# A change to a kernel

A Trainium2 kernel in Tile. Each change is traced through the code before it is run; then its result is given, and at the end why.

## The inputs

From the reference program:

~~~python
D_MODEL = 1024
BATCH = 1
SEQ = 256
DEPTH = 2
GRID_W = 64
CTX_LEN = 256
DN_HEADS = 4
DN_HEAD_DIM = 128
DN_WIDTH = DN_HEADS * DN_HEAD_DIM
DN_CONV = 3
DN_CHUNK = 64
SC_WIDTH = 512
SC_CONV = 3
NA_HEADS = 8
NA_HEAD_DIM = 64
NA_WIDTH = NA_HEADS * NA_HEAD_DIM
NA_WIN_R = 8
NA_WIN_C = 16
NA_QBLK_C = 16
NA_KBLK_C = 32
D_FF = 2816
FFN_CONV = 3
N_BRANCH = 3
ROPE_BASE = 10000.0
EPS = 1e-6
IN_SPLITS = (3 * DN_WIDTH, DN_WIDTH, 2 * DN_HEADS, 2 * DN_HEADS, 3 * SC_WIDTH, 3 * NA_WIDTH, N_BRANCH * D_MODEL)
N_IN = sum(IN_SPLITS)
kernel_name = 'hybrid_dit_gdn_shortconv_natten_convffn'
_drawn_inputs = setup_inputs
def setup_inputs(seed: int = 0) -> dict:
    key = jax.random.key(seed)
    ks = jax.random.split(key, 24)
    f32 = jnp.float32
    nrm = lambda k, shape, s: jax.random.normal(k, shape, f32) * s
    dt = jnp.exp(jax.random.uniform(ks[11], (DEPTH, 2, DN_HEADS), f32, math.log(1e-3), math.log(1e-1)))
    return {
        'x': nrm(ks[0], (BATCH, SEQ, D_MODEL), 1.0),
        'c': nrm(ks[1], (BATCH, D_MODEL), 1.0),
        'ctx': nrm(ks[2], (BATCH, CTX_LEN, D_MODEL), 1.0),
        'c_ctx': nrm(ks[3], (D_MODEL,), 1.0),
        'norm1_g': 1.0 + nrm(ks[4], (DEPTH, D_MODEL), 0.02),
        'norm2_g': 1.0 + nrm(ks[5], (DEPTH, D_MODEL), 0.02),
        'w_ada': nrm(ks[6], (DEPTH, D_MODEL, 6 * D_MODEL), 0.5 * D_MODEL ** -0.5),
        'b_ada': nrm(ks[7], (DEPTH, 6 * D_MODEL), 0.01),
        'w_in': nrm(ks[8], (DEPTH, D_MODEL, N_IN), D_MODEL ** -0.5),
        'dn_conv_w': nrm(ks[9], (DEPTH, DN_CONV, 3 * DN_WIDTH), DN_CONV ** -0.5),
        'dn_a_log': jnp.log(jax.random.uniform(ks[10], (DEPTH, 2, DN_HEADS), f32, 1.0, 16.0)),
        'dn_dt_bias': dt + jnp.log(-jnp.expm1(-dt)),
        'dn_norm_g': 1.0 + nrm(ks[12], (DEPTH, DN_HEAD_DIM), 0.02),
        'sc_conv_w': nrm(ks[13], (DEPTH, SC_CONV, SC_WIDTH), SC_CONV ** -0.5),
        'na_rpb': nrm(ks[14], (DEPTH, NA_HEADS, 2 * NA_WIN_R - 1, 2 * NA_WIN_C - 1), 0.1),
        'w_pa': nrm(ks[15], (DEPTH, DN_WIDTH, D_MODEL), DN_WIDTH ** -0.5),
        'w_pb': nrm(ks[16], (DEPTH, SC_WIDTH, D_MODEL), SC_WIDTH ** -0.5),
        'w_pc': nrm(ks[17], (DEPTH, NA_WIDTH, D_MODEL), NA_WIDTH ** -0.5),
        'w_o': nrm(ks[18], (DEPTH, D_MODEL, D_MODEL), D_MODEL ** -0.5),
        'w_up': nrm(ks[19], (DEPTH, D_MODEL, 2 * D_FF), D_MODEL ** -0.5),
        'ffn_conv_w': nrm(ks[20], (DEPTH, FFN_CONV, 2 * D_FF), FFN_CONV ** -0.5),
        'ffn_conv_b': nrm(ks[21], (DEPTH, 2 * D_FF), 0.01),
        'w_down': nrm(ks[22], (DEPTH, D_FF, D_MODEL), D_FF ** -0.5),
        'final_norm_g': 1.0 + nrm(ks[23], (D_MODEL,), 0.02),
    }
def setup_inputs(seed=0):
    import zlib
    import numpy as np
    out = dict(_drawn_inputs(seed))
    spreads = {}
    factors = {'norm1_g': 4.775,
     'norm2_g': 19.992,
     'b_ada': 3.095,
     'dn_norm_g': 63.229,
     'na_rpb': 200.0,
     'ffn_conv_b': 42.687,
     'final_norm_g': 22.92}
    for name, (base, spread) in spreads.items():
        noise = np.random.default_rng([zlib.crc32(name.encode()), seed]).standard_normal(out[name].shape)
        drawn = base * np.exp(spread * noise) if base else spread * noise
        out[name] = jnp.asarray(drawn.astype(out[name].dtype))
    for name, factor in factors.items():
        out[name] = (out[name] * factor).astype(out[name].dtype)
    return out
~~~

## The kernel

This version passes the check below. Parts that the changes do not touch are left out, as marked.

~~~python
from contextlib import ExitStack, nullcontext
import numpy as np
import concourse.bass as bass
import concourse.tile as tile
from concourse import mybir
from concourse._compat import with_exitstack
F32 = mybir.dt.float32
F32R = mybir.dt.float32r
AF = mybir.ActivationFunctionType
ALU = mybir.AluOpType
AX = mybir.AxisListType
PSUM = bass.MemoryType.PSUM
P = 128
D = 1024
KD = D // P
L = 2
T = 256
N2 = 2 * T
NH = 4
C = 64
NAH = 8
FT = 22
EPS = 1e-6
NEG = -1e30
_PAR = {}
_o = 0
for _n, _w in (("n1g", 8), ("n2g", 8), ("bada", 48), ("dnc", 36), ("scc", 12), ("fcw", 132), ("fcb", 44),
               ("dng", 1), ("dtb", 8), ("alog", 8), ("fng", 8)):
    _PAR[_n] = (_o, _o + _w)
    _o += _w
NPAR = _o
_CON = {}
_o = 0
for _n, _w in (("ident", 128), ("triS0", 128), ("triS1", 128), ("triI0", 128), ("triI1", 128), ("loc0", 64),
               ("loc1", 64), ("half", 2), ("sel", 32), ("one", 7), ("fold", 16), ("fold2", 8), ("cos", 256), ("sin", 256)):
    _CON[_n] = (_o, _o + _w)
    _o += _w
NCON = _o
TB = {"tmp": 3, "tg": 2}
WR, WS = 3, 4
YSP = (1, 0)
PRB = (3, 2)
NPX = 1
QW = (0, 0)
QX = 2
NT = (2, 2)
PINT = (1, 0)
TRK = (1, 1)
CUT = (((1, 1), (1, 1), (2, 1), (1, 2)), ((1, 1), (1, 1), (2, 2), (1, 1)))
GBK = (0,)
PRE = (12, 13, 14, 15, 20, 21)
ADS = (12, 7, 5)
ADH = 0
CTO, CTD = (2, 0), 1
NC0, NUP, HLE = 4, 2, 0
SQT, SQ0 = 4, 1
RQE, OTE, ATE, KDQ, KDC = (0, 0), 1, 0, 0, 0
BRO = (0, 1, 2)
SPIN = (0, 0)
FILL = ((3, 0, 0, 0), (0, 3, 2, 2))
AOF, AOE = 4, 0
UT = 0
QO = (0, 1)
LOE = ((0, 0, 3, 0), (4, 2, 3, 2))
PB = (3, 3, 2)
NQ, NK, NV, GK, GQ, GV, SCT, ZT, GT = 0, 4, 8, 12, 16, 20, 24, 36, 40
@with_exitstack
def trunk(ctx, tc, xin, cin, con, par, w_ad0, w_ada, w_in, w_ab, bias, w_p, w_o, w_up, w_dn, out, dbg=None):
    nc = tc.nc
    V, A, G, PE = nc.vector, nc.scalar, nc.gpsimd, nc.tensor
    RQ = [(V, G)[i] for i in RQE]
    st = ctx.enter_context(tc.tile_pool(name="st", bufs=1))
    wp = ctx.enter_context(tc.tile_pool(name="wp", bufs=2))
    pp = ctx.enter_context(tc.tile_pool(name="pp", bufs=PB[0], space=PSUM))
    pg = ctx.enter_context(tc.tile_pool(name="pg", bufs=PB[1], space=PSUM))
    pq = ctx.enter_context(tc.tile_pool(name="pq", bufs=PB[2], space=PSUM))
    cst = st.tile([P, NCON], F32, name="cst")
    G.dma_start(cst, con)
    pars = []
    for l in range(L):
        t = st.tile([P, NPAR], F32, name=f"par{l}")
        G.dma_start(t, par[l])
        pars.append(t)
    def K(name, a=None, b=None):
        s, e = _CON[name]
        return cst[:, s:e]
    ident = K("ident")
    halfc = K("half")
# ... lines 89 to 93 left out
    dummy = st.tile([P, 1], F32, name="dummy")
    epsc = st.tile([P, 1], F32, name="epsc")
    V.memset(epsc, EPS)
    nAs = [st.tile([P, 8], F32, name=f"nA{l}") for l in range(L)]
    def dump(name, ap):
        if dbg is not None and name in dbg:
            nc.sync.dma_start(dbg[name], ap)
    def tmp(name, tag="tmp"):
        return wp.tile([P, 512], F32, tag=tag, bufs=TB[tag], name=name)
    def pbank(name):
        return pp.tile([P, 512], F32, tag="pp", name=name)
    def gbank(name):
        return pg.tile([P, 512], F32, tag="pg", name=name)
    def abank(name):
        return pq.tile([P, 512], F32, tag="pq", name=name)
    def wraw(src, n, name):
        t = wp.tile([P, 1024], F32, tag="wraw", bufs=WR, name=name)
        nc.sync.dma_start(t[:, :n], src)
        return t[:, :n]
    def araw(src):
        t = wp.tile([P, 1024], F32, tag="araw", bufs=2, name="araw")
        nc.sync.dma_start(t, src)
        return t
    lo_n, lo_every, cuts = [0], [0], [(1, 1)]
    def wsplit(src, k, m=128, pool=None, bufs=WS, dst=None):
        raw = wraw(src.rearrange("p a b -> p (a b)"), k * m, "wr").rearrange("p (a b) -> p a b", b=m)
        pool = wp if pool is None else pool
        if dst is not None:
            hi, lo = dst
        else:
            hi = pool.tile([P, 8, 128], F32R, tag="whi", bufs=bufs, name="whi")[:, :k, :m]
            lo = pool.tile([P, 8, 128], F32R, tag="wlo", bufs=bufs, name="wlo")[:, :k, :m]
        lo_n[0] += 1
        E_ = G if lo_every[0] and lo_n[0] % lo_every[0] == 0 else V
        na, nb = cuts[0] if k == KD and m == P else (1, 1)
        for i in range(na):
            c = slice(i * k // na, (i + 1) * k // na)
            A.copy(hi[:, c], raw[:, c])
        for i in range(nb):
            c = slice(i * k // nb, (i + 1) * k // nb)
            E_.tensor_tensor(lo[:, c], raw[:, c], hi[:, c].bitcast(F32), ALU.subtract)
        return hi, lo
    def split(hi, lo, src):
        A.copy(hi, src)
        V.tensor_tensor(lo, src, hi.bitcast(F32), ALU.subtract)
    def mm3(ps, w, xh, xl, k, n, first, last):
        hi, lo = w
        for i in range(k):
            PE.matmul(ps, hi[:, i, :], xh[:, i, n], start=first and i == 0, stop=False)
            PE.matmul(ps, hi[:, i, :], xl[:, i, n], start=False, stop=False)
            mm = PE.matmul(ps, lo[:, i, :], xh[:, i, n], start=False, stop=last and i == k - 1)
        return mm
    ALLN, LAT = slice(0, N2), slice(T, N2)
    def left(name, l):
        return tc.tile_pool(name=f"{name}{l}", bufs=1, reuse_waits="tile")
    def right(name, l):
        return tc.tile_pool(name=f"{name}{l}", bufs=1, side="right", reuse_waits="tile")
    X0 = ExitStack()
    x = X0.enter_context(left("x0", 0)).tile([P, KD, N2], F32, name="x0")
    a0p = X0.enter_context(left("a0", 0))
    s0p = X0.enter_context(left("s0", 0))
    cc = st.tile([P, KD, 32], F32, name="cc")
    nc.sync.dma_start(cc, cin)
    A.activation(cc, cc, AF.Silu)
    mods = [st.tile([P, 2, 48], F32, name=f"mod{l}") for l in range(L)]
    def ada_first(q, pool):
        ps = abank("adaps")
        for k2 in range(4):
            r = pool.tile([P, 1024], F32, tag="a0", bufs=16, name="a0")
            nc.sync.dma_start(r, w_ad0[q, k2])
            for kk in range(2):
                k = 2 * k2 + kk
                for t in range(4):
                    c0 = kk * 512 + t * 128
                    PE.matmul(ps[32 * t : 32 * t + 32, :P], cc[:, k, :], r[:, c0 : c0 + P], start=k == 0, stop=k == KD - 1)
        yield
        row = tmp("adarow")
        kp = tc.keep_in_program_order
        kp(A.copy(row[:, :P], ps[:, :P]))
        pt = abank("adapt")
        kp(PE.matmul(pt[:, :8], row[:, :P], K("fold2"), start=True, stop=True))
        ptv = pt[:, :8].rearrange("p (a j i) -> p i a j", a=2, j=2)
        s0 = _PAR["bada"][0]
        part = lambda ap: ap.rearrange("p (a j) -> p a j", a=2)[:, :, 2 * q : 2 * q + 2]
        for i in range(2):
            kp(V.tensor_tensor(part(mods[0][:, i, 0:16]), ptv[:, i], part(pars[0][:, s0 : s0 + 16]), ALU.add))
        yield
    def ada_all():
        pairs = ((0, 1), (0, 2), (1, 0), (1, 1), (1, 2))
        steps = [(2 * (g - 1 if l == 0 else g + 2), k) for l, g in pairs for k in range(KD)]
        def load():
            if steps:
                g, k = steps.pop(0)
                return [araw(w_ada[g + a, k]) for a in range(2)]
        nxt = load()
        for l, g in pairs:
            ps = abank("adaps")
            for k in range(KD):
                yield
                for a in range(2):
                    for t in range(2):
                        c = 64 * a + 32 * t
                        PE.matmul(ps[c : c + 32, :], cc[:, k, :], nxt[a][:, t * 512 : t * 512 + 512], start=k == 0, stop=k == KD - 1)
                nxt = load()
            row = tmp("adarow")
            A.copy(row, ps)
            pt = abank("adapt")
            for b in range(4):
                PE.matmul(pt[:, 8 * b : 8 * b + 8], row[:, b * P : b * P + P], K("fold2"), start=True, stop=True)
            ptv = pt[:, :32].rearrange("p (b t i) -> p i t b", t=4, i=2)
            s0 = _PAR["bada"][0] + g * 16
            for i in range(2):
                V.tensor_tensor(mods[l][:, i, g * 16 : g * 16 + 16].rearrange("p (t b) -> p t b", b=4), ptv[:, i],
                                pars[l][:, s0 : s0 + 16].rearrange("p (t b) -> p t b", b=4), ALU.add)
        yield
    OTB = (pbank, gbank, abank)[OTE]
    ATC, KDE, NAX = (A.copy, V.tensor_copy, G.tensor_copy)[ATE], (V, G)[KDQ], 1
    KD2 = (A.copy, V.tensor_copy, G.tensor_copy)[KDC]
    ada_gen = ada_all()
    ada_at, ada_on = [0], []
    def ada_to(n):
        if not ada_on:
            ada_on.append(1)
            next(ada_gen)
        while ada_at[0] < n:
            next(ada_gen)
            ada_at[0] += 1
    st_n = [0]
    class Stat:
        def __init__(self, sa, n, cut=None):
            self.sa, self.n, self.w = sa, n, n.stop - n.start
            self.parts = [n]
            if cut is not None:
                m = (n.start + n.stop) // 2
                self.parts = [slice(m, n.stop), slice(n.start, m)]
            self.ps, self.sq = {}, {}
        def add(self, x, j, p=None):
            sa = self.sa
            t = self.n if p is None else self.parts[p]
            c = slice(t.start - self.n.start, t.stop - self.n.start)
            if j == 0:
                A.activation(sa[:, c], x[:, j, t], AF.Square)
                return
            if not p:
                self.sq[j] = tmp("sq")
            sq = self.sq[j]
            A.activation(sq[:, c], x[:, j, t], AF.Square)
            if j == (SQT if st_n[0] else SQ0):
                A.activation(dummy, sq[:, 0:1], AF.Sqrt)
            st_n[0] += j == KD - 1
            if j < KD - 1:
                V.tensor_tensor(sa[:, c], sa[:, c], sq[:, c], ALU.add)
            for q, m in enumerate(self.parts):
                if j < KD - 2 or p not in (None, q):
                    continue
                if j == KD - 2:
                    self.ps[q] = (gbank if q else abank)("stat")
                nt, b0 = (m.stop - m.start) // P, (m.start - self.n.start) // P
                for b in range(nt):
                    PE.matmul(self.ps[q][:, 0:nt], (sa, sq)[j - KD + 2][:, (b0 + b) * P : (b0 + b + 1) * P], one[:, 3 - b : 3 - b + nt],
                              start=j == KD - 2 and b == 0, stop=j == KD - 1 and b == nt - 1)
    def rstd_bc(stat, p):
        nt = (stat.parts[p].stop - stat.parts[p].start) // P
        sm = wp.tile([P, 16], F32, tag="nsm", bufs=1, name="nsm")
        A.activation(sm[:, 0:nt], stat.ps[p][:, 0:nt], AF.Sqrt, scale=1.0 / D, bias=epsc)
        V.reciprocal(sm[:, 4 : 4 + nt], sm[:, 0:nt])
        bank = gbank("nbc")
        for b in reversed(range(nt)):
            PE.transpose(bank[:, b * P : b * P + P], sm[:, 4 + b : 5 + b].to_broadcast([P, P]), ident)
        return bank
    class Norm:
        def __init__(self, stat, x, l, gname, sc_idx, sh_idx, hh, hl):
            self.stat, self.x, self.l, self.hh, self.hl = stat, x, l, hh, hl
            self.gs, self.sc, self.sh = _PAR[gname][0], sc_idx * 8, sh_idx * 8
            self.mc = wp.tile([P, 2, 8], F32, tag="mcol", bufs=2, name="mcol")
            self.bc, self.done = {}, 0
        def scales(self, j):
            for i in range(2):
                V.scalar_tensor_tensor(self.mc[:, i, j : j + 2], mods[self.l][:, i, self.sc + j : self.sc + j + 2], 1.0,
                                       pars[self.l][:, self.gs + j : self.gs + j + 2], ALU.add, ALU.mult)
        def rstd(self, p):
            self.bc[p] = rstd_bc(self.stat, p)
        def chunk(self, p, j):
            n, hx, x, hh, hl = self.stat.parts[p], tmp("hx"), self.x, self.hh, self.hl
            pieces = [n] if n.stop <= T or n.start >= T else [LAT, slice(0, T)]
            for tk in pieces:
                i = int(tk.start < T)
                a = slice(tk.start - n.start, tk.stop - n.start)
                hv = hx[:, a]
                sh = mods[self.l][:, i, self.sh + j : self.sh + j + 1]
                V.scalar_tensor_tensor(hv, x[:, j, tk], self.mc[:, i, j : j + 1], self.bc[p][:, a], ALU.mult, ALU.mult)
                A.activation(hh[:, j, tk], hv, AF.Identity, bias=sh)
                (G if HLE and j % HLE == 1 else V).scalar_tensor_tensor(hl[:, j, tk], hv, sh, hh[:, j, tk].bitcast(F32), ALU.add, ALU.subtract)
    def conv3(dst, ps, wc, nseg, b=None):
        pv = ps.rearrange("p (s t) -> p s t", t=T)[:, :nseg, :]
        if b is None:
            A.activation(dst, pv, AF.Copy, scale=wc(1))
        else:
            A.activation(dst, pv, AF.Identity, scale=wc(1), bias=b)
        V.scalar_tensor_tensor(dst[:, :, 1:T], pv[:, :, 0 : T - 1], wc(0), dst[:, :, 1:T], ALU.mult, ALU.add)
        V.scalar_tensor_tensor(dst[:, :, 0 : T - 1], pv[:, :, 1:T], wc(2), dst[:, :, 0 : T - 1], ALU.mult, ALU.add)
    def pcol(l, name, i):
        s, _ = _PAR[name]
        return pars[l][:, s + i : s + i + 1]
# ... lines 298 to 300 left out
    hh = hp.tile([P, KD, N2], F32R, name="hh")
    hl = hp.tile([P, KD, N2], F32R, name="hl")
    stat = Stat(a0p.tile([P, N2], F32, name="sa"), ALLN)
    for j in range(KD):
        stat.add(x, j)
    for l in range(L):
        last = l == L - 1
        NA_ = LAT if last else ALLN
        NW = NA_.stop - NA_.start
        N0 = NA_.start
        SQ = (1,) if last else (0, 1)
        ns = len(SQ)
        OW = slice(0, NW)
        pre = {}
        lo_every[0], cuts[0] = LOE[l][0], CUT[l][0]
        wab = tmp("wab", "tg")[:, : KD * 32].rearrange("p (a b) -> p a b", b=32).bitcast(F32R)
        adf = {}
        def before(q):
            if l == 0:
                if q == 0:
                    adf[0] = ada_first(0, a0p)
                    next(adf[0])
                next(adf[q])
                if q < 3:
                    adf[q + 1] = ada_first(q + 1, a0p)
                    next(adf[q + 1])
            if q == QW[l]:
                raw = wraw(w_ab[l].rearrange("p a b -> p (a b)"), KD * 16, "wr").rearrange("p (a b) -> p a b", b=16)
                A.copy(wab[:, :, 0:16], raw)
                V.tensor_tensor(wab[:, :, 16:32], raw, wab[:, :, 0:16].bitcast(F32), ALU.subtract)
                for i in range(NT[l]):
                    pre[GK + i] = wsplit(w_in[l, GK + i], KD)
            if q == QX and l == 0:
                for i in range(NT[l], NT[l] + NPX):
                    pre[PRE[i]] = wsplit(w_in[l, PRE[i]], KD, pool=s0p, bufs=NPX)
        first = {}
        def pin(mm, on):
            if on and PINT[l]:
                tc.keep_in_program_order(mm)
        ends = {}
        def ab_chunk(k, n):
            mms = [(hh, 32), (hl, 16)]
            for i, (x_, w) in enumerate(mms if k == 0 else mms[::-1]):
                mm = PE.matmul(first["ab"][:w, n], wab[:, k, :w], x_[:, k, n], start=k == 0 and w == 32, stop=k == KD - 1 and w == 32)
                pin(mm, i == 0)
            return mm
        def mm3_chunk(t, k, n):
            hi, lo = pre[t]
            for i, (a, b) in enumerate(((hi, hh), (hi, hl), (lo, hh))):
                mm = PE.matmul(first[t][:, n], a[:, k, :], b[:, k, n], start=k == 0 and i == 0, stop=k == KD - 1 and i == 2)
                pin(mm, i == 0)
            return mm
        def after(j, p, n):
            if j < 2 * QW[l]:
                return
            if not first:
                first["ab"] = pbank("pab")
# ... lines 358 to 360 left out
            if TRK[l]:
                todo = [(t, k) for k in range(0 if j == 2 * QW[l] else j, j + 1) for t in ts]
            else:
                todo = [(t, k) for t in ts for k in range(KD)] if j == KD - 1 else []
            for t, k in todo:
                with tc.issue_after(ends[t, p - 1].ins) if p and k == 0 else nullcontext():
                    ends[t, p] = ab_chunk(k, n) if t == "ab" else mm3_chunk(t, k, n)
            if l == 1 and p == len(stat.parts) - 1:
                ada_to(16 + sum(ADS[:2]) + (j + 1) * ADS[2] // KD)
        if l == 0:
            norm = Norm(stat, x, l, "n1g", 1, 0, hh, hl)
        for p, n in enumerate(stat.parts):
            norm.rstd(p) if p not in norm.bc else None
            for j in range(KD):
                if j % 2 == 0 and p == 0:
                    before(j // 2)
                    if j >= norm.done:
# ... lines 378 to 384 left out
        def proj(ti, n, name="prj", bank=pbank):
            if ti in first:
                return first.pop(ti)
            w = pre.pop(ti) if ti in pre else wsplit(w_in[l, ti], KD)
            ps = bank(name)
            mm3(ps[:, : n.stop - n.start], w, hh, hl, KD, n, True, True)
            return ps
        RX = ExitStack()
        rp = RX.enter_context(left("r", l))
        q_ = rp.tile([P, NH, NW], F32, name="q_")
        y_b = rp.tile([P, 4, NW], F32, name="y_b")
        ktok = rp.tile([P, 2, 2, NH, P], F32, name="ktok")
        KX = ExitStack()
        k_ = KX.enter_context(left("kx", l)).tile([P, NH, N2], F32, name="k_")
        GX = ExitStack()
        gv = GX.enter_context(left("gv", l))
        v_ = gv.tile([P, NH, N2], F32, name="v_")
        BX = ExitStack()
        gk = BX.enter_context(right("gk", l))
        SX = ExitStack()
        g1 = SX.enter_context(right("g1", l))
        vpr = g1.tile([P, 2, 2, NH, P], F32, name="vpr")
        cols = gk.tile([P, 736], F32, name="cols")
        oacc = gk.tile([P, ns, 2, NH, P], F32, name="oacc")
        attn = g1.tile([P, 2, ns, 2, NH, C], F32, name="attn")
        wts = [g1.tile([P, NH, P], F32, name=f"wt{o}") for o in range(2)]
        ats = [g1.tile([P, NH, P], F32, name=f"at{i}") for i in range(2)]
        for t in wts + ats:
            G.memset(t, 0.0)
        Tf = g1.tile([P, 2, 16, 32], F32, name="Tf")
        Zc = g1.tile([P, 16, 32], F32, name="Zc")
        co = [0]
        def col(n):
            v = cols[:, co[0] : co[0] + n]
            co[0] += n
            assert co[0] <= 736, co[0]
            return v
        def gproj(ti, dst, ci, n):
            for i in range(4):
                ps = proj(ti + i, n, bank=gbank if ti == GK and i in GBK else pbank)
                dv = dst[:, i].rearrange("p (s t) -> p s t", t=T)
                conv3(dv, ps, lambda tap: pcol(l, "dnc", tap * 12 + ci + i), dv.shape[1])
            A.activation(dst, dst, AF.Silu)
        def rope(xx, E_):
            for hv in range(2):
                hs_ = slice(2 * hv, 2 * hv + 2)
                r1 = tmp("r1", "tg").rearrange("p (h t) -> p h t", t=T)
                r2_ = tmp("r2", "tg").rearrange("p (h t) -> p h t", t=T)
                E_.tensor_tensor(r2_[0:64], xx[64:128, hs_], sinT[64:128].unsqueeze(1).to_broadcast([64, 2, T]), ALU.mult)
                E_.tensor_tensor(r2_[64:128], xx[0:64, hs_], sinT[0:64].unsqueeze(1).to_broadcast([64, 2, T]), ALU.mult)
                V.tensor_tensor(r1, xx[:, hs_], cosT.unsqueeze(1).to_broadcast([P, 2, T]), ALU.mult)
                V.tensor_tensor(xx[:, hs_], r1, r2_, ALU.add)
# ... lines 437 to 453 left out
        def paired(src, n):
            dst = col(8 * n)
            dv, sv = (ap.rearrange("p (x b h) -> p x b h", b=2, h=4) for ap in (dst, src))
            V.tensor_copy(dst[0:64], src[0:64])
            for b in range(2):
                V.tensor_copy(dv[64:128, :, b], sv[64:128, :, 1 - b])
            return dst
# ... lines 461 to 515 left out
        def ci_(o, s, b, h):
            return ((o * 2 + s) * 2 + b) * 4 + h
        PX = ExitStack()
        prx = PX.enter_context(right("prx", l))
        X = prx.tile([P, 2, 2, 2, NH, C], F32, name="X")
        E = prx.tile([P, 2, 2, 2, NH, C], F32, name="E")
        def gram(dst, si, s, p, rsrc, c0):
            pk = gbank("gram")
            t0 = s * T + p * P
            for h in range(NH):
                for hf in range(2):
                    a = 64 * hf
                    PE.matmul(pk[a : a + 64, h * 64 : (h + 1) * 64], k_[:, h, t0 + a : t0 + a + 64], rsrc[:, h, c0 + a : c0 + a + 64],
                              start=True, stop=True)
            gr = pk[:, :256].rearrange("p (h c) -> p h c", c=64)
            for o in range(2):
                V.tensor_tensor(dst[:, o, si, p], gr, E[:, o, s, p], ALU.mult)
# ... lines 533 to 563 left out
        Bk = wp.tile([P, 1024], F32, tag="araw", bufs=2, name="Bk").rearrange("p (a b) -> p a b", b=32)
        tm = prb.tile([P, 256], F32, name="tm")
        Tl = prb.tile([P, 2, 16, 32], F32, name="Tl")
        ax = wp.tile([P, 1024], F32, tag="araw", bufs=2, name="ax").rearrange("p (x m c) -> p x m c", x=2, c=32)
        Tt, Yc = ax[:, 0], ax[:, 1]
        XL = Tl
# ... lines 570 to 586 left out
        def totok(src, dst):
            for s in range(2):
                for p in range(2):
                    pt = gbank("tk")
                    for h in range(NH):
                        PE.transpose(pt[:, h * 128 : (h + 1) * 128], src[:, h, s * T + p * P : s * T + p * P + P], ident)
                    for hf in range(2):
                        rs = slice(64 * hf, 64 * hf + 64)
                        b = p if hf == 0 else 1 - p
                        A.copy(dst[rs, s, b].rearrange("p h d -> p (h d)"), pt[rs, :])
# ... lines 597 to 621 left out
        T_ = [Tf[:, 0], Tf[:, 1]]
        TT_ = [Tl[:, 0], Tt]
# ... lines 624 to 644 left out
            def fproj(ti):
                hi, lo = wsplit(w_in[l, ti], KD)
                ps = pbank("prj")
                for k in range(KD):
                    for i, (a, b) in enumerate(((hi, hh), (hi, hl), (lo, hh))):
                        mm = PE.matmul(ps[:, OW], a[:, k, :], b[:, k, NA_], start=k == 0 and i == 0, stop=k == KD - 1 and i == 2)
                        if in_scan[0]:
                            tc.keep_in_program_order(mm)
                        yield ps
# ... lines 654 to 669 left out
        def fill(n):
            for _ in range(n * FILL[l][3]):
                next(sc_gen, None)
        def mm(*a, **k):
            i_ = PE.matmul(*a, **k)
            if SPIN[l]:
                tc.keep_in_program_order(i_)
        def build(s, n):
# ... lines 678 to 694 left out
            if not (s == 1 and n == 3):
                kd = sc_.tile([P, NH, P], F32, tag="kd", bufs=2, name="kd")
                KDE.tensor_tensor(kd, ktok[:, s, b], esuf[:, c0 : c0 + 4].unsqueeze(2).to_broadcast([P, NH, P]), ALU.mult)
            return wt, atx, kd
        S = None
        built = build(0, 0)
        late = []
        def run_late():
            while late:
                late.pop(0)()
        for s in range(2):
            for n in range(4):
# ... lines 707 to 715 left out
                if not fin:
                    Sn = sc_.tile([P, NH, 2, P], F32, tag="S", bufs=2, name="S")
# ... lines 718 to 720 left out
                for hs, gs in grp:
# ... lines 722 to 730 left out
                    rr = sc_.tile([P, 2, P], F32, tag="rr", bufs=2, name="rr")
# ... lines 732 to 739 left out
                for (hs, gs), pa, rr in zip(grp, pas, rrs):
                    vn = sc_.tile([P, 2, P], F32, tag="vn", bufs=2, name="vn")
# ... lines 742 to 749 left out
                if want_o:
                    pos = []
                    for hs, gs in grp:
                        po = abank("po2")
                        pos.append(po)
                        if S is not None:
                            ot = oacc[:, si, b, gs] if n < 2 else sc_.tile([P, 2, P], F32, tag="ot", bufs=2, name="ot")
# ... lines 757 to 781 left out
                        def add_out(ov=ov, po=po, ot=ot, first=S is None, n=n):
                            pov = po[:, 256:].rearrange("p (h d) -> p h d", d=128)
                            if first:
                                V.tensor_copy(ov, pov)
                            else:
                                V.tensor_tensor(ov, ov, pov, ALU.add)
                                if n >= 2:
                                    G.tensor_tensor(ov, ov, ot, ALU.add)
# ... lines 790 to 792 left out
                if not fin:
                    S = Sn
# ... lines 795 to 833 left out
        MX = ExitStack()
        ys, yhl = {1: y_b, 0: y_a, 2: y_c}, {}
        def ysplit(br):
            for i in range(4):
                split(yhl[br][0][:, i], yhl[br][1][:, i], ys[br][:, i])
        if last:
            yp_ = MX.enter_context(right("yp", l))
            yt = lambda name, pool: pool.tile([P, 4, NW], F32R, name=name)
            yhl[1] = yt("yh1", yp_), yt("yl1", yp_)
            yhl[0] = yt("yh0", yp_), yt("yl0", yp_)
        with left("at", l) as at:
            for i in range(4):
# ... lines 846 to 849 left out
                bt = at.tile([P, 2, 6, 64], F32, tag="bt", bufs=1, name="bt")
                G.dma_start(bt.rearrange("p a b c -> p (a b c)"), bias[l, i])
                kk = at.tile([P, 2, N2], F32R, tag="kk", bufs=2, name="kk")
                kl = at.tile([P, N2], F32R, tag="kl", bufs=2, name="kl")
                qq = at.tile([P, 2, NW], F32R, tag="qq", bufs=2, name="qq")
                ps = proj(NK + i, ALLN)
                hb = [slice(0, 64), slice(64, 128)]
                for hs in range(2):
                    A.copy(kk[hb[hs], hs], ps[hb[hs]])
                for hs in range(2):
                    V.tensor_tensor(kl[hb[hs]], ps[hb[hs]], kk[hb[hs], hs].bitcast(F32), ALU.subtract)
                    KD2(kk[hb[1 - hs], hs], ps[hb[hs]])
                ps = proj(NQ + i, NA_)
                for hs in range(2):
                    A.activation(qq[hb[hs], hs], ps[hb[hs], :NW], AF.Copy, scale=0.125)
                for hs in range(2):
                    V.scalar_tensor_tensor(qq[hb[1 - hs], hs], ps[hb[hs], :NW], 0.125, qq[hb[hs], hs].bitcast(F32), ALU.mult, ALU.subtract)
                if i % 2 == 0:
                    vh = at.tile([P, 2, KD, P], F32R, tag="vh", bufs=1, name="vh")
                    vl = at.tile([P, 2, KD, P], F32R, tag="vl", bufs=1, name="vl")
                    vtok = wp.tile([P, 1024], F32, tag="araw", bufs=2, name="vtok").rearrange("p (a b) -> p a b", b=2 * P)
                    for a in range(2):
                        wsplit(w_in[l, NV + i + a], KD, dst=(vh[:, a], vl[:, a]))
                    for b in range(4):
                        ps = pbank("pv")
                        n = slice(b * P, b * P + P)
                        for k in range(KD):
                            PE.matmul(ps[:, : 2 * P], hh[:, k, n], vh[:, :, k, :], start=k == 0, stop=False)
                            PE.matmul(ps[:, : 2 * P], hl[:, k, n], vh[:, :, k, :], start=False, stop=False)
                            PE.matmul(ps[:, : 2 * P], hh[:, k, n], vl[:, :, k, :], start=False, stop=k == KD - 1)
                        A.copy(vtok[:, b], ps[:, : 2 * P])
                for si, s in enumerate(SQ):
                    nkt = 4 if s == 1 else 2
                    nk = nkt * P
                    po = abank("po")
                    for t in range(2):
                        for hs in range(2):
# ... lines 887 to 891 left out
                            pr = at.tile([P, 512], F32, tag="pr", bufs=PRB[l], name="pr")
                            sm = at.tile([P, 8], F32, tag="asm", bufs=4, name="asm")
                            V.tensor_reduce(sm[:, 0:1], pl[:, 0:T], AX.X, ALU.max)
                            if s == 1:
# ... lines 896 to 899 left out
                                V.tensor_scalar(sm[:, 2:3], sm[:, 0:1], sm[:, 1:2], -1.0, ALU.max, ALU.mult)
                                A.activation(pr[:, T:], pr[:, T:], AF.Exp, bias=sm[:, 2:3], accum_out=sm[:, 3:4])
                            else:
                                V.tensor_scalar(sm[:, 2:3], sm[:, 0:1], -1.0, None, ALU.mult)
                            A.activation(pr[:, :T], pl[:, :T], AF.Exp, bias=sm[:, 2:3], accum_out=sm[:, 4:5])
                            if s == 1:
                                V.tensor_tensor(sm[:, 4:5], sm[:, 3:4], sm[:, 4:5], ALU.add)
                            V.reciprocal(sm[:, 5:6], sm[:, 4:5])
                            V.tensor_scalar(pr[:, :nk], pr[:, :nk], sm[:, 5:6], None, ALU.mult)
                            ptp = abank("ptp")
                            for b in range(nkt):
                                PE.transpose(ptp[:, b * 128 : (b + 1) * 128], pr[:, b * 128 : (b + 1) * 128], ident)
                            pts = at.tile([P, 512], F32, tag="pts", bufs=2, name="pts")
                            A.copy(pts[:, :nk], ptp[:, :nk])
                            for b in range(nkt):
                                PE.matmul(po[rb, t * P : t * P + P], vtok[:, b, i % 2 * P + hs * 64 : i % 2 * P + hs * 64 + 64], pts[:, b * 128 : (b + 1) * 128],
                                          start=b == 0, stop=b == nkt - 1)
                    V.tensor_copy(y_c[:, i, si * T : (si + 1) * T], po[:, :T])
            dump(f"y_c{l}", y_c)
        lo_every[0], cuts[0] = LOE[l][3], CUT[l][3]
        ada_to(40 * l)
        KX.close()
        ylp = RX.enter_context(left("yl", l))
        if last:
            yhl[2] = yt("yh2", ylp), yt("yl2", ylp)
        else:
            yp_ = MX.enter_context(right("yp", l))
            for br in BRO:
                yhl[br] = tuple((ylp if br == 0 and n == "l" else yp_).tile([P, 4, NW], F32R, name=f"y{n}{br}") for n in "hl")
        mp = MX.enter_context(right("mg", l))
        mh = mp.tile([P, KD, NW], F32R, name="mh")
        ml = mp.tile([P, KD, NW], F32R, name="ml")
        for j in range(KD):
            acc = tmp("acc")
            for bi, br in enumerate(BRO):
                ps = proj(GT + 3 * j + br, NA_)
                gt = tmp("gt", "tg")[:, OW]
                A.activation(gt, ps[:, OW], AF.Sigmoid)
                w = wsplit(w_p[l, j, br], 4)
                if j == 0 and (not last or br == 2 or YSP[br] > 3):
                    ysplit(br)
                py = gbank("pyp")
                mm3(py[:, OW], w, yhl[br][0], yhl[br][1], 4, OW, True, True)
                if bi == 0:
                    V.tensor_tensor(acc[:, OW], py[:, OW], gt, ALU.mult)
                else:
                    V.tensor_tensor(gt, py[:, OW], gt, ALU.mult)
                    V.tensor_tensor(acc[:, OW], acc[:, OW], gt, ALU.add)
                if l == 0:
                    ada_to(min(16, max(0, (3 * j + bi + 1 - AOF) * 16 // (24 - AOF - AOE))))
            split(mh[:, j], ml[:, j], acc[:, OW])
        RX.close()
        if l == 0:
            x = ctx.enter_context(left("x", 0)).tile([P, KD, N2], F32, name="x")
            for j in range(KD):
                nc.sync.dma_start(x[:, j], xin[:, j])
        def residual(ps, j, gi, n):
            for tk in [n] if n.stop <= T or n.start >= T else [slice(0, T), LAT]:
                i = int(tk.start < T)
                V.scalar_tensor_tensor(x[:, j, tk], ps[:, tk.start - N0 : tk.stop - N0], mods[l][:, i, gi * 8 + j : gi * 8 + j + 1],
                                       x[:, j, tk], ALU.mult, ALU.add)
        def last_tiles(js, mms, gi, norm):
            banks = {j: pbank("pcut") for j in js}
            for p, n in enumerate(norm.stat.parts):
                with tc.issue_after(end.ins) if p else nullcontext():
                    for j in js:
                        end = mms(banks[j], j, n)
                for j in js:
                    residual(banks[j], j, gi, n)
                    norm.stat.add(x, j, p)
                norm.rstd(p)
                if p == 0:
                    for j in range(0, KD, 2):
                        norm.scales(j)
                    for j in range(NC0):
                        norm.chunk(0, j)
            norm.done = NC0
        SA = ExitStack()
        cut = CTO[l]
        stat = Stat(SA.enter_context(left("sa", l)).tile([P, NW], F32, name="sa"), NA_, cut or None)
# ... lines 980 to 995 left out
        with right("f", l) as fp:
            fh = fp.tile([P, FT, NW], F32R, name="fh")
            fl = fp.tile([P, FT, NW], F32R, name="fl")
            ups = {}
            def up(i, ab):
                w = wsplit(w_up[l, i, ab], KD)
                ps = pbank("pup") if ab == 0 else gbank("pup2")
                return w, ps
            for p, n in enumerate(stat.parts):
# ... lines 1005 to 1010 left out
                for t in ((0, 0), (0, 1), (1, 0), (1, 1))[:NUP]:
# ... lines 1012 to 1014 left out
                    with tc.issue_after(ups[t, 0].ins) if p else nullcontext():
                        ups[t, 0] = mm3(ps[:, n.start - N0 : n.stop - N0], w, hh, hl, KD, n, True, True)
            for i in range(FT):
                uv = []
                for ab in range(2):
                    if (i, ab) in ups:
                        ps = ups[i, ab][1]
                    else:
                        w, ps = up(i, ab)
                        mm3(ps[:, OW], w, hh, hl, KD, NA_, True, True)
                    u = fp.tile([P, NW], F32, tag="u", bufs=6, name="u") if l == 1 else tmp("u", "tg" if ab == UT else "tmp")
                    ti = ab * FT + i
                    conv3(u.rearrange("p (s t) -> p s t", t=T), ps, lambda tap: pcol(l, "fcw", tap * 44 + ti), ns, b=pcol(l, "fcb", ti))
                    uv.append(u)
                A.activation(uv[0], uv[0], AF.Silu)
                V.tensor_tensor(uv[0], uv[0], uv[1], ALU.mult)
                split(fh[:, i], fl[:, i], uv[0])
                if not last:
                    ada_to(16 + (i + 1) * ADS[0] // FT)
            cut = 0 if last else CTD
            stat = Stat((fp.tile([P, NW], F32, tag="u", bufs=6, name="sa") if l == 1 else tmp("sa", "tg")), NA_, cut or None)
            norm = None if last else Norm(stat, x, l + 1, "n1g", 1, 0, hh, hl)
            dks = ((0, 8), (8, 8), (16, 6))
            dsplit = lambda j: [wsplit(w_dn[l, j][:, k0 : k0 + kn], kn) for k0, kn in dks]
            def dmm(ps, j, n, w):
                nw = slice(n.start - N0, n.stop - N0)
                for (k0, kn), w in zip(dks, dsplit(j) if w is None else w):
                    mm = mm3(ps[:, nw], w, fh[:, k0 : k0 + kn], fl[:, k0 : k0 + kn], kn, nw, k0 == 0, k0 == 16)
                return mm
            for j in range(KD):
                if j == KD - 1 and cut:
                    ada_to(16 + ADS[0] + ADS[1])
                    w = dsplit(j)
                    last_tiles([j], lambda ps, j, n: dmm(ps, j, n, w), 5, norm)
                    break
                ps = pbank("pdn")
                for (k0, kn) in dks:
                    w = wsplit(w_dn[l, j][:, k0 : k0 + kn], kn)
                    mm3(ps[:, OW], w, fh[:, k0 : k0 + kn], fl[:, k0 : k0 + kn], kn, OW, k0 == 0, k0 == 16)
                if not last:
                    ada_to(16 + ADS[0] + min(ADS[1], (j + 1) * ADS[1] // (KD - ADH)))
                residual(ps, j, 5, NA_)
                stat.add(x, j)
                if last:
                    A.activation(x[:, j, LAT], x[:, j, LAT], AF.Copy, scale=pcol(0, "fng", j))
        dump(f"x{l}", x)
    bc = rstd_bc(stat, 0)
    for j in range(0, KD, 2):
        xv = x[:, j : j + 2, LAT]
        V.tensor_tensor(xv, xv, bc[:, :T].unsqueeze(1).to_broadcast([P, 2, T]), ALU.mult)
        nc.sync.dma_start(out[:, j : j + 2], xv)
def _consts():
    c = np.zeros((P, NCON), np.float32)
    def put(name, a):
        s, e = _CON[name]
        c[:, s:e] = a
# ... lines 1071 to 1076 left out
        before = i[:, None] < i[None, :]
        after = i[:, None] > i[None, :]
# ... lines 1079 to 1097 left out
def _prep(x, c, ctx, c_ctx, norm1_g, norm2_g, w_ada, b_ada, w_in, dn_conv_w, dn_a_log, dn_dt_bias, dn_norm_g, sc_conv_w,
# ... lines 1099 to 1111 left out
    par = np.zeros((L, P, NPAR), np.float32)
    def put(l, name, a):
        s, e = _PAR[name]
        par[l, :, s:e] = a
    for l in range(L):
        put(l, "n1g", f(norm1_g)[l].reshape(8, P).T)
        put(l, "n2g", f(norm2_g)[l].reshape(8, P).T)
        put(l, "bada", f(b_ada)[l].reshape(48, P).T)
        dn = f(dn_conv_w)[l][:, np.concatenate([qkv_cols["k"], qkv_cols["q"], qkv_cols["v"]])]
        put(l, "dnc", dn.reshape(36, P).T)
        put(l, "scc", f(sc_conv_w)[l].reshape(12, P).T)
        put(l, "fcw", f(ffn_conv_w)[l].reshape(132, P).T)
        put(l, "fcb", f(ffn_conv_b)[l].reshape(44, P).T)
        put(l, "dng", f(dn_norm_g)[l][:, None])
        for name, a in (("dtb", f(dn_dt_bias)[l]), ("alog", f(dn_a_log)[l])):
            put(l, name, np.concatenate([np.broadcast_to(a.reshape(1, 8), (64, 8)), np.broadcast_to(a[::-1].reshape(1, 8), (64, 8))], 0))
        put(l, "fng", f(final_norm_g).reshape(8, P).T)
    r["par"] = par
    wa = f(w_ada)
    r["w_ad0"] = wa[0, :, :2048].reshape(4, 2, P, 2, 4, 2, P).transpose(4, 0, 2, 1, 3, 5, 6).reshape(4, 4, P, 1024)
    wr = wa.reshape(L, KD, P, 6, 1024).transpose(0, 3, 1, 2, 4)
    r["w_ada"] = np.concatenate([wr[0, 2:], wr[1]], 0)
    wi = f(w_in)
    o_z, o_a, o_b, o_sc, o_na, o_g = 1536, 2048, 2056, 2064, 3600, 5136
    order = [o_na + np.arange(1536)]
    order += [qkv_cols["k"], qkv_cols["q"], qkv_cols["v"]]
    for i in range(4):
        b = np.arange(i * 128, (i + 1) * 128)
        order += [o_sc + 512 + b, o_sc + 1024 + b, o_sc + b]
    order.append(o_z + np.arange(512))
    for j in range(KD):
        b = np.arange(j * 128, (j + 1) * 128)
        order += [o_g + b, o_g + 1024 + b, o_g + 2048 + b]
    order = np.concatenate(order)
    tl = lambda w, k: w.reshape(L, k, P, -1, P).transpose(0, 3, 2, 1, 4)
    r["w_in"] = tl(wi[:, :, order], KD)
    r["w_ab"] = wi[:, :, o_a : o_a + 16].reshape(L, KD, P, 16).transpose(0, 2, 1, 3)
    r["w_p"] = np.stack([tl(f(w), 4) for w in (w_pa, w_pb, w_pc)], 2)
    r["w_o"] = tl(f(w_o), KD)
    r["w_up"] = tl(f(w_up), KD).reshape(L, 2, FT, P, KD, P).transpose(0, 2, 1, 3, 4, 5)
    r["w_dn"] = tl(f(w_down), FT)
    rl, cq = np.arange(P) // 64, np.arange(P) % 64
    slot, ck = np.arange(6), np.arange(64)
    dr_ = (slot[None, :] - 2 - rl[:, None]) + 7
    dc = ck[None, :] - cq[:, None] + 15
    cs = np.clip(cq - 8, 0, 48)
    ok = (ck[None, :] >= cs[:, None]) & (ck[None, :] < cs[:, None] + 16)
    g = f(na_rpb)[:, :, dr_[:, :, None], np.clip(dc, 0, 30)[:, None, :]]
    g = np.where(ok[None, None, :, None, :], g, np.float32(NEG))
    r["bias"] = g.reshape(L, 4, 2, P, 6, 64).transpose(0, 1, 3, 2, 4, 5).reshape(L, 4, P, -1)
    return {k: np.ascontiguousarray(v) for k, v in r.items()}
_ORDER = ["xin", "cin", "con", "par", "w_ad0", "w_ada", "w_in", "w_ab", "bias", "w_p", "w_o", "w_up", "w_dn"]
def kernel(**inputs):
    import concourse.bacc as _bacc
    from concourse.bass_utils import run_bass_kernel_spmd as _run
    arrays = _prep(**{k: np.asarray(v) for k, v in inputs.items()})
    nc = _bacc.Bacc("TRN2", target_bir_lowering=False, num_devices=1)
    args = [nc.dram_tensor(n, arrays[n].shape, F32, kind="ExternalInput").ap() for n in _ORDER]
    o = nc.dram_tensor("yout", (P, KD, T), F32, kind="ExternalOutput").ap()
    with tile.TileContext(nc) as tc:
        trunk(tc, *args, o)
    r = _run(nc, [{n: arrays[n] for n in _ORDER}], core_ids=[0])
    y = np.asarray(r.results[0]["yout"])
    return np.ascontiguousarray(y.transpose(2, 1, 0).reshape(1, T, D))
~~~

## The check

Each version is built for the chip and then run in the instruction-level simulator with its race detector on. The run must end, and the outputs must be finite and agree with the reference within bounds. A version can fail by a data race, a semaphore race, a deadlock, NaN or inf, wrong values, a read of memory that it has not written, or a refusal by the build. The simulator fills memory that was never written with NaN and refuses most reads of bytes that still belong to an earlier tile. Tile gives a tile its slot at its first write; tiles of one tag take their slots in the order in which the code first writes them, while other ready work may be reordered; a deadlock over slots is found when the kernel is built.

## Change 1, to the kernel above

~~~diff
--- before.py
+++ after.py
@@ -37,7 +37,7 @@
     _o += _w
 NCON = _o
 TB = {"tmp": 3, "tg": 2}
-WR, WS = 3, 4
+WR, WS = 3, 3
 YSP = (1, 0)
 PRB = (3, 2)
 NPX = 1
@@ -49,8 +49,7 @@
 CUT = (((1, 1), (1, 1), (2, 1), (1, 2)), ((1, 1), (1, 1), (2, 2), (1, 1)))
 GBK = (0,)
 PRE = (12, 13, 14, 15, 20, 21)
-ADS = (12, 7, 5)
-ADH = 0
+ADT = (8, 24, 16, 32)
 CTO, CTD = (2, 0), 1
 NC0, NUP, HLE = 4, 2, 0
 SQT, SQ0 = 4, 1
@@ -58,14 +57,13 @@
 BRO = (0, 1, 2)
 SPIN = (0, 0)
 FILL = ((3, 0, 0, 0), (0, 3, 2, 2))
-AOF, AOE = 4, 0
 UT = 0
 QO = (0, 1)
 LOE = ((0, 0, 3, 0), (4, 2, 3, 2))
 PB = (3, 3, 2)
 NQ, NK, NV, GK, GQ, GV, SCT, ZT, GT = 0, 4, 8, 12, 16, 20, 24, 36, 40
 @with_exitstack
-def trunk(ctx, tc, xin, cin, con, par, w_ad0, w_ada, w_in, w_ab, bias, w_p, w_o, w_up, w_dn, out, dbg=None):
+def trunk(ctx, tc, xin, cin, cbin, con, par, w_ad0, w_ada, w_in, w_ab, bias, w_p, w_o, w_up, w_dn, out, dbg=None):
     nc = tc.nc
     V, A, G, PE = nc.vector, nc.scalar, nc.gpsimd, nc.tensor
     RQ = [(V, G)[i] for i in RQE]
@@ -152,7 +150,7 @@
     x = X0.enter_context(left("x0", 0)).tile([P, KD, N2], F32, name="x0")
     a0p = X0.enter_context(left("a0", 0))
     s0p = X0.enter_context(left("s0", 0))
-    cc = st.tile([P, KD, 32], F32, name="cc")
+    cc = a0p.tile([P, KD, 32], F32, name="cc")
     nc.sync.dma_start(cc, cin)
     A.activation(cc, cc, AF.Silu)
     mods = [st.tile([P, 2, 48], F32, name=f"mod{l}") for l in range(L)]
@@ -178,33 +176,26 @@
         for i in range(2):
             kp(V.tensor_tensor(part(mods[0][:, i, 0:16]), ptv[:, i], part(pars[0][:, s0 : s0 + 16]), ALU.add))
         yield
+    cb = st.tile([P, 2, D], F32, name="cb")
+    macc = st.tile([P, 2, 8], F32, name="macc")
     def ada_all():
-        pairs = ((0, 1), (0, 2), (1, 0), (1, 1), (1, 2))
-        steps = [(2 * (g - 1 if l == 0 else g + 2), k) for l, g in pairs for k in range(KD)]
+        steps = [(l, a, b) for l in range(L) for a in range(0 if l else 2, 6) for b in range(8)]
+        todo = list(range(len(steps)))
         def load():
-            if steps:
-                g, k = steps.pop(0)
-                return [araw(w_ada[g + a, k]) for a in range(2)]
+            if todo:
+                return araw(w_ada[todo.pop(0)])
         nxt = load()
-        for l, g in pairs:
-            ps = abank("adaps")
-            for k in range(KD):
-                yield
-                for a in range(2):
-                    for t in range(2):
-                        c = 64 * a + 32 * t
-                        PE.matmul(ps[c : c + 32, :], cc[:, k, :], nxt[a][:, t * 512 : t * 512 + 512], start=k == 0, stop=k == KD - 1)
-                nxt = load()
-            row = tmp("adarow")
-            A.copy(row, ps)
-            pt = abank("adapt")
-            for b in range(4):
-                PE.matmul(pt[:, 8 * b : 8 * b + 8], row[:, b * P : b * P + P], K("fold2"), start=True, stop=True)
-            ptv = pt[:, :32].rearrange("p (b t i) -> p i t b", t=4, i=2)
-            s0 = _PAR["bada"][0] + g * 16
-            for i in range(2):
-                V.tensor_tensor(mods[l][:, i, g * 16 : g * 16 + 16].rearrange("p (t b) -> p t b", b=4), ptv[:, i],
-                                pars[l][:, s0 : s0 + 16].rearrange("p (t b) -> p t b", b=4), ALU.add)
+        for l, a, b in steps:
+            yield
+            for i in range(1 if l == L - 1 and a >= 2 else 2):
+                prod = tmp("aprod").bitcast(mybir.dt.bfloat16)
+                V.scalar_tensor_tensor(prod, nxt, 1.0, cb[:, i], ALU.mult, ALU.mult, accum_out=macc[:, i, b : b + 1])
+            nxt = load()
+            if b == 7:
+                n = 1 if l == L - 1 and a >= 2 else 2
+                s0 = _PAR["bada"][0] + a * 8
+                V.tensor_tensor(mods[l][:, :n, a * 8 : a * 8 + 8], macc[:, :n],
+                                pars[l][:, s0 : s0 + 8].unsqueeze(1).to_broadcast([P, n, 8]), ALU.add)
         yield
     OTB = (pbank, gbank, abank)[OTE]
     ATC, KDE, NAX = (A.copy, V.tensor_copy, G.tensor_copy)[ATE], (V, G)[KDQ], 1
@@ -268,7 +259,7 @@
             self.mc = wp.tile([P, 2, 8], F32, tag="mcol", bufs=2, name="mcol")
             self.bc, self.done = {}, 0
         def scales(self, j):
-            for i in range(2):
+            for i in range(1 if self.stat.n.start >= T else 2):
                 V.scalar_tensor_tensor(self.mc[:, i, j : j + 2], mods[self.l][:, i, self.sc + j : self.sc + j + 2], 1.0,
                                        pars[self.l][:, self.gs + j : self.gs + j + 2], ALU.add, ALU.mult)
         def rstd(self, p):
@@ -321,6 +312,9 @@
                     adf[0] = ada_first(0, a0p)
                     next(adf[0])
                 next(adf[q])
+                if q == 3:
+                    nc.sync.dma_start(cb, cbin)
+                    A.activation(cb, cb, AF.Silu)
                 if q < 3:
                     adf[q + 1] = ada_first(q + 1, a0p)
                     next(adf[q + 1])
@@ -365,8 +359,6 @@
             for t, k in todo:
                 with tc.issue_after(ends[t, p - 1].ins) if p and k == 0 else nullcontext():
                     ends[t, p] = ab_chunk(k, n) if t == "ab" else mm3_chunk(t, k, n)
-            if l == 1 and p == len(stat.parts) - 1:
-                ada_to(16 + sum(ADS[:2]) + (j + 1) * ADS[2] // KD)
         if l == 0:
             norm = Norm(stat, x, l, "n1g", 1, 0, hh, hl)
         for p, n in enumerate(stat.parts):
@@ -864,6 +856,8 @@
                     A.activation(qq[hb[hs], hs], ps[hb[hs], :NW], AF.Copy, scale=0.125)
                 for hs in range(2):
                     V.scalar_tensor_tensor(qq[hb[1 - hs], hs], ps[hb[hs], :NW], 0.125, qq[hb[hs], hs].bitcast(F32), ALU.mult, ALU.subtract)
+                if l == 0:
+                    ada_to((i + 1) * ADT[0] // 4)
                 if i % 2 == 0:
                     vh = at.tile([P, 2, KD, P], F32R, tag="vh", bufs=1, name="vh")
                     vl = at.tile([P, 2, KD, P], F32R, tag="vl", bufs=1, name="vl")
@@ -917,7 +911,8 @@
                     V.tensor_copy(y_c[:, i, si * T : (si + 1) * T], po[:, :T])
             dump(f"y_c{l}", y_c)
         lo_every[0], cuts[0] = LOE[l][3], CUT[l][3]
-        ada_to(40 * l)
+        if l == 0:
+            ada_to(ADT[0])
         KX.close()
         ylp = RX.enter_context(left("yl", l))
         if last:
@@ -946,7 +941,7 @@
                     V.tensor_tensor(gt, py[:, OW], gt, ALU.mult)
                     V.tensor_tensor(acc[:, OW], acc[:, OW], gt, ALU.add)
                 if l == 0:
-                    ada_to(min(16, max(0, (3 * j + bi + 1 - AOF) * 16 // (24 - AOF - AOE))))
+                    ada_to(ADT[0] + (3 * j + bi + 1) * ADT[1] // 24)
             split(mh[:, j], ml[:, j], acc[:, OW])
         RX.close()
         if l == 0:
@@ -1030,7 +1025,7 @@
                 V.tensor_tensor(uv[0], uv[0], uv[1], ALU.mult)
                 split(fh[:, i], fl[:, i], uv[0])
                 if not last:
-                    ada_to(16 + (i + 1) * ADS[0] // FT)
+                    ada_to(sum(ADT[:2]) + (i + 1) * ADT[2] // FT)
             cut = 0 if last else CTD
             stat = Stat((fp.tile([P, NW], F32, tag="u", bufs=6, name="sa") if l == 1 else tmp("sa", "tg")), NA_, cut or None)
             norm = None if last else Norm(stat, x, l + 1, "n1g", 1, 0, hh, hl)
@@ -1043,7 +1038,7 @@
                 return mm
             for j in range(KD):
                 if j == KD - 1 and cut:
-                    ada_to(16 + ADS[0] + ADS[1])
+                    ada_to(sum(ADT))
                     w = dsplit(j)
                     last_tiles([j], lambda ps, j, n: dmm(ps, j, n, w), 5, norm)
                     break
@@ -1052,7 +1047,7 @@
                     w = wsplit(w_dn[l, j][:, k0 : k0 + kn], kn)
                     mm3(ps[:, OW], w, fh[:, k0 : k0 + kn], fl[:, k0 : k0 + kn], kn, OW, k0 == 0, k0 == 16)
                 if not last:
-                    ada_to(16 + ADS[0] + min(ADS[1], (j + 1) * ADS[1] // (KD - ADH)))
+                    ada_to(sum(ADT[:3]) + (j + 1) * ADT[3] // KD)
                 residual(ps, j, 5, NA_)
                 stat.add(x, j)
                 if last:
@@ -1129,8 +1124,9 @@
     r["par"] = par
     wa = f(w_ada)
     r["w_ad0"] = wa[0, :, :2048].reshape(4, 2, P, 2, 4, 2, P).transpose(4, 0, 2, 1, 3, 5, 6).reshape(4, 4, P, 1024)
-    wr = wa.reshape(L, KD, P, 6, 1024).transpose(0, 3, 1, 2, 4)
-    r["w_ada"] = np.concatenate([wr[0, 2:], wr[1]], 0)
+    wr = wa.reshape(L, D, 48, P).transpose(0, 2, 3, 1)
+    r["w_ada"] = np.concatenate([wr[0, 16:], wr[1]], 0)
+    r["cbin"] = np.broadcast_to(np.stack([f(c)[0], f(c_ctx)]), (P, 2, D))
     wi = f(w_in)
     o_z, o_a, o_b, o_sc, o_na, o_g = 1536, 2048, 2056, 2064, 3600, 5136
     order = [o_na + np.arange(1536)]
@@ -1160,7 +1156,7 @@
     g = np.where(ok[None, None, :, None, :], g, np.float32(NEG))
     r["bias"] = g.reshape(L, 4, 2, P, 6, 64).transpose(0, 1, 3, 2, 4, 5).reshape(L, 4, P, -1)
     return {k: np.ascontiguousarray(v) for k, v in r.items()}
-_ORDER = ["xin", "cin", "con", "par", "w_ad0", "w_ada", "w_in", "w_ab", "bias", "w_p", "w_o", "w_up", "w_dn"]
+_ORDER = ["xin", "cin", "cbin", "con", "par", "w_ad0", "w_ada", "w_in", "w_ab", "bias", "w_p", "w_o", "w_up", "w_dn"]
 def kernel(**inputs):
     import concourse.bacc as _bacc
     from concourse.bass_utils import run_bass_kernel_spmd as _run
~~~

### Trace

1. The diff in order.
 - `WS` goes 4 to 3: tags `whi`/`wlo` in `wp`.
 - `ADS`, `ADH`, `AOF`, `AOE` go; `ADT = (8, 24, 16, 32)` comes.
 - `trunk` and `_ORDER` gain `cbin`, DRAM [P,2,1024].
 - `cc` moves from `st` to `a0p`.
 - New `cb` [P,2,1024] and `macc` [P,2,8] in `st`. `ada_all` drops its PE/abank path and uses Vector `scalar_tensor_tensor` with `accum_out`, one `araw` per step and an `aprod` in tag `tmp`.
 - `scales` does one column set when the stat starts at T.
 - `before(3)` in layer 0 loads `cb` and applies Silu.
 - The `ada_to` calls in `after`, attention, merge, FFN and down are moved or renumbered.
 - `_prep` relays `w_ada` and builds `cbin`.

2. Space. `whi` plus `wlo` lose one slot each of 8*128*4 = 4096 B, so 8192 B less. `cb` adds 8192 B, `macc` 64 B, and `cc` takes 1024 B out of `st` and puts it in `a0p`. While `a0p` is open the net is +64 B; later it is −960 B. Is the a0 phase near 208 KiB? `a0` is 64 KiB, `x0` 16, `hh`+`hl` 32, `sa` 2, the s0p pair 8, `wp` about 54 after the change (wraw 12, araw 8, whi/wlo 24, tmp 6, tg 4), `st` about 22. That is near 199 KiB, under by more than 5 KiB. Closed.

3. Does `WS = 3` lock up? `dsplit(j)` makes three pairs (k 8, 8, 6) and `last_tiles` uses them for p = 0 and 1: three held, three slots, and no `wsplit` falls between. The next pair is `before(0)` of layer 1, written after both `dmm` calls in code. `pre` holds GK and GK+1, two slots, and `gproj(GK+2)` has the third. PRE[2] goes to `s0p` with its own count. `ups` with `NUP = 2` holds two. The `[6, 7]` cut of `w_o` is in left-out lines; two tiles would hold two pairs. `fproj` holds one pair over its yields. The other lines of the scan are left out. No printed place needs four.

4. `cc` in `a0p`: who reads it? Only `ada_first`, in `PE.matmul(... cc[:, k, :] ...)`, q = 0 to 3, called from `before`. The new `ada_all` does not read it. Its write by DMA and Silu comes first. The close of `X0` is in left-out lines, but `ada_first(3, a0p)` allocates `a0` tiles from that same pool, so the pool is open through the last matmuls. Closed.

5. `cb`: the DMA and `A.activation(cb, cb, AF.Silu)` stand at q == 3, j = 6, p = 0 of layer 0. The first reader is step 0 of `ada_all`, at `ada_to` in attention of layer 0. Written before read. `cbin` row 0 is `f(c)[0]`, row 1 `c_ctx`; `int(tk.start < T)` gives 1 for the context half and 0 for LAT, which agrees. The argument order `xin, cin, cbin, con` is the same in the signature and `_ORDER`.

6. Weight layout. `wa.reshape(L, D, 48, P).transpose(0, 2, 3, 1)` gives (L,48,P,D). `wr[0,16:]` has 32 tiles, `wr[1]` 48: 80 in all, each [P,1024], as `araw` needs. Step index for l = 0 is (a−2)*8+b, column tile a*8+b−16: first 16 → 0, last 47 → 31. For l = 1, a = 0, b = 0 is 32, `wr[1,0]`. Partition p of tile a*8+b is output column (a*8+b)*128+p; `bada` is `.reshape(48, P).T`, the same column. The sum runs over D on the free axis against `cb[:, i]`. Values agree.

7. Step counts. ADT sums to 80 and `steps` has 32 + 48 = 80. The first `next` loads tile 0 and stops at the first yield. Each later one does a step; the 80th does the last step, including its b == 7 add, and stops at the final `yield`, so no StopIteration. Attention: 2, 4, 6, 8. Merge: 8+1 up to 8+24 = 32. FFN: 32+(i+1)*16//22 up to 48. Down: j = 0 gives 52, j = 6 gives 76, then `sum(ADT)` is 80 before `last_tiles`.

8. Is each `mods` slice written before its reader? Layer 0 a = 2..5 is finished by 32, the end of merge; output residual, norm2 and residual gate 5 come after. Layer 1 needs all before `norm.scales(j)` in `last_tiles`, and 80 is reached first. Columns 0..15 of `mods[0]` still come from `ada_first`.

9. For l = 1, a ≥ 2 only i = 0 is written. Who reads i = 1? `scales` for norm2 has `self.stat.n.start >= T`, so range(1). `chunk` and `residual` on LAT take i = 0. Norm1 of layer 1 has a stat over ALLN and reads a = 0 and 1, both written for two rows. No NaN column is read.

10. `araw` slots, 2, shared with `vtok`, `Bk`, `ax`. At i = 0 steps 0 and 1 run and tile 2 is waiting in slot A; `vtok` takes B and stays through i = 1. At i = 1, step 2 reads A before `load()` writes tile 3, so A is free for it; then step 3, tile 4. At i = 2 steps 4 and 5 run through A, then the next `vtok` waits for the attention matmuls of i = 1, which are earlier in code and need no `araw`. At i = 3 the same. No cycle. `Bk` and `ax` of layer 0 come before tile 0 in code; in layer 1 `load()` has already returned None.

11. `tmp` slots, 3. In merge `acc` is live through three branches while six `aprod` tiles pass. Could one need the slot of `acc`? With strict rotation the third would. In the unchanged `last_tiles`, `sq[7]` is live over p = 0 while four `hx` tiles pass through the same tag, and that version builds. Slots come from those that are free, and `aprod` has two beside `acc`. Each `aprod` is written and never read, so it is freed at once. In `last_tiles([6, 7])` two `sq` are held, with no `ada_to` inside.

12. Operand legality. `tmp("aprod").bitcast(bfloat16)` turns 512 fp32 into 1024 bf16, 2048 B, the shape of `nxt` and `cb[:, i]`. All are in SBUF at partition 0, so both inputs start in one quadrant. `accum_out` is fp32 [P,1]. Does the bf16 output trip a low-precision check? The sum goes to fp32 `macc`, and the Vector page in the Trainium skill gives fp32 compute; the bf16 product is discarded. How the builder treats this form, and whether its accumulator sums and overwrites, is not on the printed lines. A residual doubt.

13. `macc` reuse: the b == 7 add reads it, the next a writes it, all on Vector and tracked by Tile. The accumulator write followed by a read needs a semaphore on the same engine, by the Trainium skill's page on VectorE; Tile emits it from tracked access. Columns b = 0..7 for i < n are all written before the add. The add has [P,n,8] on all three operands.

14. Removed readers: `ADS`, `AOF`, `AOE` and `ADH` have no printed use left. The two abank tiles per group go with their own matmuls and copies, so no wait is orphaned.

15. No printed line leads to a fault. The riskiest access is the vector product with `accum_out=macc[:, i, b : b + 1]` and a bf16 discard tile; the fp32 `macc` and the complete eight columns before the b == 7 add close it. The remaining risk is a builder refusal of that form. The forecast is a pass.

Verdict before the run: it passes the check (chance of passing: 84 in 100).

### Result

The version passed the check. It also gave the right result on a Trainium2 chip.

## Why change 1 passed

A near version read memory that it had not written, or went out of bounds:

~~~text
RuntimeError: Attempt to read data for sbuf tensor mod1_95 (id: 16) accessed memory that's uninitialized
~~~

From that version to this one:

~~~diff
--- before.py
+++ after.py
@@ -260,5 +260,5 @@
             self.bc, self.done = {}, 0
         def scales(self, j):
-            for i in range(2):
+            for i in range(1 if self.stat.n.start >= T else 2):
                 V.scalar_tensor_tensor(self.mc[:, i, j : j + 2], mods[self.l][:, i, self.sc + j : self.sc + j + 2], 1.0,
                                        pars[self.l][:, self.gs + j : self.gs + j + 2], ALU.add, ALU.mult)
~~~

The easiest break is the part of `mods[1]` that the new `ada_all` never writes. With `for i in range(1 if l == L - 1 and a >= 2 else 2)` and the matching `n`, the last layer gets only row `i` = 0 for `a` = 2 to 5, columns 16 to 47. The replaced `ada_all` wrote both rows for every group, which is what protected `for i in range(2)` in `scales`.

The line that keeps the change right is `for i in range(1 if self.stat.n.start >= T else 2)`. In layer 1 `NA_` is `LAT`, slice(256, 512), so a stat over it starts at `T` and row 1 is skipped. `residual` and `chunk` take `int(tk.start < T)` = 0 there. Layer 1's first norm has a stat over `ALLN` and reads row 1 of `a` = 0 and 1 only, which is written.

The near version differs only in that loop and stopped on `mod1_95`, "uninitialized". The message gives neither column nor instruction; likely it was the layer 1 `norm2_g` call of `scales`, whose construction is left out. The rule comes from the code and the message: bytes that a Vector instruction such as the one in `scales` reads must have been written, even if the result goes unused.

The trace in hindsight. The forecast was right. Step 9 decided it: it names the unwritten row, the `range(1)` guard and the index 0 in `chunk` and `residual`, and so closes the near version's fault. Step 2's "`st` about 22" is not borne out by the printed lines: the printed `st` tiles sum to 16,980 B, about 17 KiB, though left-out lines may add more. Step 3 is false for layer 0 in "`gproj(GK+2)` has the third": `PRE[2]` is 14, which is `GK + 2`, so that tile is the one held in `s0p`, and only layer 1 splits it in `wp`. Step 8 overstates in "Layer 1 needs all before `norm.scales(j)`": that norm reads only `a` = 0 and 1. Step 10 is loose in "At i = 3 the same": `i % 2 == 0` gives no new `vtok` there. The result settles the doubt of step 12 on `accum_out` with a bf16 discard tile, and that of step 11 on `tmp` slots. Step 3 (the `w_o` cut, the scan), step 4 (the close of `X0`) and step 9 (the second norm of layer 1) rested partly on left-out lines.

To carry over. When a change stops computing part of a table for one layer, list every reader of that table, including helpers that prepare values nobody uses later, and check that each one's loop bound shrinks under the same condition.
